# A change to a kernel

A Trainium2 kernel in raw Bass. Each change is traced through the code before it is run; then its result is given, and at the end why.

## The inputs

From the reference program:

~~~python
D_MODEL = 2048
BATCH = 1
SEQ = 256
DEPTH = 2
GRID_W = 64
CTX_LEN = 256
Q_BLOCK = 128
ROPE_THETA = 10000.0
EPS = 1e-6
ALPHA = (2 * DEPTH) ** 0.25
BETA = (8 * DEPTH) ** -0.25
N_EVEN = (DEPTH + 1) // 2
N_ODD = DEPTH // 2
CONV_WIDTH = D_MODEL // 2
CONV_SIZE = 3
MLA_HEADS = D_MODEL // 256
MLA_Q_RANK = 512
MLA_KV_RANK = 512
MLA_NOPE = 128
MLA_ROPE = 64
MLA_V = 128
MIX_EVEN = CONV_WIDTH + MLA_HEADS * MLA_V
EVEN_IN = 3 * CONV_WIDTH + MLA_Q_RANK + MLA_KV_RANK + MLA_ROPE + MIX_EVEN
GQA_HEAD_DIM = 128
GQA_HEADS = D_MODEL // GQA_HEAD_DIM
GQA_KV_HEADS = GQA_HEADS // 4
GQA_GROUP = GQA_HEADS // GQA_KV_HEADS
MIX_ODD = GQA_HEADS * GQA_HEAD_DIM
ODD_IN = MIX_ODD + 2 * GQA_KV_HEADS * GQA_HEAD_DIM + MIX_ODD
DEPTH_2 = 1
W_BRANCH = D_MODEL // 2
N_BRANCH = 3
NA_HEADS = 16
NA_HEAD_DIM = W_BRANCH // NA_HEADS
NA_WIN_H = 8
NA_WIN_W = 16
POOL_WINDOWS = (2, 4, 8, 16)
POOL_GROUPS = len(POOL_WINDOWS)
POOL_GROUP_DIM = W_BRANCH // POOL_GROUPS
RWKV_LORA = 64
def setup_inputs(seed=0):
    out = dict(first_inputs(seed))
    for name, value in second_inputs(seed + 1).items():
        if name != "x":
            out[name + "_2"] = value
    return out
def setup_inputs(seed=0):
    import zlib
    import numpy as np
    out = dict(_drawn_inputs(seed))
    spreads = {}
    factors = {'ctx': 8.0,
     'c_ctx': 4.717,
     'b_mod': 8.0,
     'a_q_norm': 8.0,
     'a_w_qb': 8.0,
     'a_kv_norm': 8.0,
     'a_w_kvb': 4.69,
     'c_w_in': 3.213,
     'c_q_norm': 8.0,
     'c_k_norm': 8.0,
     'c_w_out': 3.177,
     'norm_g_2': 3.87,
     'b_mod_2': 3.977,
     'na_rpb_2': 200.0,
     'pool_scale_2': 14.931,
     'rw_w2_2': 8.0,
     'rw_k_k_2': 128.843,
     'rw_k_a_2': 4.744,
     'rw_lnx_g_2': 64.0,
     'rw_lnx_b_2': 200.0}
    for name, (base, spread) in spreads.items():
        noise = np.random.default_rng([zlib.crc32(name.encode()), seed]).standard_normal(out[name].shape)
        drawn = base * np.exp(spread * noise) if base else spread * noise
        out[name] = jnp.asarray(drawn.astype(out[name].dtype))
    for name, factor in factors.items():
        out[name] = (out[name] * factor).astype(out[name].dtype)
    return out
~~~

## The kernel

This version passes the check below. Parts that the changes do not touch are left out, as marked.

~~~python
import math
from contextlib import ExitStack
import concourse.bass as bass
from concourse import mybir
F32 = mybir.dt.float32
ALU = mybir.AluOpType
ACT = mybir.ActivationFunctionType
AX = mybir.AxisListType.X
ds = bass.ds
P = 128
D = 2048
SEQ = 256
W = D // 2
KD = D // P
NCH = 512
# ... lines 16 to 25 left out
W_CHUNK = 64
HG = 4
N_LEVELS = 5
def padded_row(tb):
    return (tb // 2) * (SEQ + 2) + 1 + (tb % 2) * P
def all_dma(eng, pairs, sem):
# ... lines 32 to 34 left out
def seed(eng, *sems):
    for sem in sems:
        eng.sem_inc(sem, 1)
def wait(eng, sem, count):
    eng.wait_ge(sem, count + 1)
def gemm(nc, name, act_tile, KT, segments, kmap="kp", side=None):
# ... lines 41 to 43 left out
    with ExitStack() as st:
        wbuf = [st.enter_context(nc.sbuf_tensor(f"{name}_w{s}", [P, KT, NCH], F32)) for s in range(2)]
        stage = [st.enter_context(nc.sbuf_tensor(f"{name}_o{s}", [P, 4, NCH], F32)) for s in range(2)]
        ps = [st.enter_context(nc.psum_tensor(f"{name}_ps{s}", [P, 4, NCH], F32)) for s in range(2)]
# ... lines 48 to 56 left out
        def walk(eng, piece):
            uses, tiles, g = [0, 0], [0, 0], 0
            for seg in segments:
# ... lines 60 to 62 left out
                pairs = full // 2 if full >= 4 else 0
# ... lines 64 to 116 left out
def turn(nc, name, ident, tiles, width, out, norm=False, scale=None, shift=None):
# ... lines 118 to 121 left out
    with ExitStack() as st:
# ... lines 123 to 126 left out
        stat = st.enter_context(nc.sbuf_tensor(f"{name}_stat", [P, 4], F32))
        ps = [st.enter_context(nc.psum_tensor(f"{name}_ps{s}", [P, NCH], F32)) for s in range(4)]
        loaded = [nc.alloc_semaphore(f"{name}_loaded{s}") for s in range(2)]
        read_out = [nc.alloc_semaphore(f"{name}_read_out{s}") for s in range(2)]
        ready, turned, squared, rooted = [nc.alloc_semaphore(f"{name}_{s}")
# ... lines 132 to 143 left out
        def evict(eng, n, tb, part):
            for b in range(part, NB, 2):
                eng.wait_ge(turned, NB * n + b + 1)
# ... lines 147 to 155 left out
                last.then_inc(read_out[part], 1)
        @block.sync
        def _(sp):
            for n, tb, terms, s, loads, count in plan:
                if n >= 2:
                    sp.wait_ge(turned, NB * (n - 1))
                all_dma(sp, loads, loaded[s])
        @block.vector
        def _(v):
            for n, tb, terms, s, loads, count in plan:
# ... lines 166 to 173 left out
                if norm:
# ... lines 175 to 178 left out
                    v.tensor_scalar(stat[:, 1:2], stat[:, 0:1], 1.0 / width, EPS,
                                    ALU.mult, ALU.add).then_inc(squared, 1)
# ... lines 181 to 185 left out
                v.sem_inc(ready, 1)
# ... lines 187 to 195 left out
        def _(pe):
            per = [(NB + 1) // 2, NB // 2]
            for n, tb, terms, s, loads, count in plan:
                pe.wait_ge(ready, n + 1)
                for b in range(NB):
# ... lines 201 to 205 left out
                    mm.then_inc(turned, 1)
def columns(nc, name, ident, jobs):
    with ExitStack() as st:
# ... lines 209 to 211 left out
        ps = [st.enter_context(nc.psum_tensor(f"{name}_ps{n}", [P, P], F32)) for n in range(len(jobs))]
        loaded, added, turned = [nc.alloc_semaphore(f"{name}_{s}")
# ... lines 214 to 225 left out
        def _(v):
# ... lines 227 to 231 left out
            v.sem_inc(added, 1)
            for n, (rows, plus, o) in enumerate(jobs):
                v.wait_ge(turned, n + 1)
                v.tensor_copy(o, ps[n][:, :R[n]])
        @block.tensor
        def _(pe):
            pe.wait_ge(added, 1)
            for n in range(len(jobs)):
                pe.transpose(ps[n][:, :R[n]], a[n][:, :], ident[:R[n], :R[n]]).then_inc(turned, 1)
def add_and_norm(nc, name, tiles, gates, gain, bias, alpha, layer_norm):
    NG = len(gates)
    with ExitStack() as st:
# ... lines 244 to 247 left out
        stat = st.enter_context(nc.sbuf_tensor(f"{name}_stat", [P, 8], F32))
        vec_loaded, squared, rooted, normed = [nc.alloc_semaphore(f"{name}_{s}")
                                               for s in ("vec_loaded", "squared", "rooted", "normed")]
        loaded = [nc.alloc_semaphore(f"{name}_loaded{s}") for s in range(2)]
# ... lines 252 to 265 left out
        def _(v):
# ... lines 267 to 270 left out
            for n, (x, y, dst, g) in enumerate(tiles):
# ... lines 272 to 285 left out
                v.tensor_scalar(stat[:, 3:4], stat[:, 2:3], 1.0 / D, EPS, ALU.mult, ALU.add).then_inc(squared, 1)
# ... lines 287 to 303 left out
def rotate_heads(nc, name, items, cos_sin, gains=None):
# ... lines 305 to 307 left out
    def make(st):
# ... lines 309 to 312 left out
        stat = st.enter_context(nc.sbuf_tensor(f"{name}_stat", [P, 4, hmax], F32))
        half = st.enter_context(nc.sbuf_tensor(f"{name}_half", [P, hmax], F32))
        tables, squared, rooted, done, half_made = [nc.alloc_semaphore(f"{name}_{s}")
                                                    for s in ("tables", "squared", "rooted", "done", "half_made")]
        loaded = [nc.alloc_semaphore(f"{name}_loaded{s}") for s in range(2)]
# ... lines 318 to 322 left out
        def gpsimd_program(pool):
# ... lines 324 to 327 left out
            if gains:
                pool.memset(half[:, :], 0.5).then_inc(half_made, 1)
                pool.wait_ge(half_made, 1)
            for n, (arr, H, _d, tb, gl) in enumerate(items):
                if gains:
                    pool.wait_ge(squared, n + 1)
                    pool.tensor_tensor(stat[:, 2, :H], stat[:, 1, :H], half[:, :H], ALU.pow).then_inc(rooted, 1)
# ... lines 335 to 339 left out
        def vector_program(v):
            v.wait_ge(tables, 16 * n_tables)
            for n, (arr, H, _d, tb, gl) in enumerate(items):
# ... lines 343 to 345 left out
                if gains:
# ... lines 347 to 350 left out
                    v.tensor_scalar(stat[:, 1, :H], stat[:, 0, :H], 1.0 / d, EPS, ALU.mult, ALU.add).then_inc(squared, 1)
# ... lines 352 to 373 left out
                v.sem_inc(done, 1)
# ... lines 375 to 382 left out
def attention(nc, name, ident, loops, heads, q_tiles, parts, q_src, k_src, v_src, dv, out,
# ... lines 384 to 396 left out
    with ExitStack() as st:
        def sb(n, shape):
            return st.enter_context(nc.sbuf_tensor(f"{name}_{n}", shape, F32))
# ... lines 400 to 403 left out
        mk = sb("mask", [P, q_tiles, 2 * P]) if bias else None
# ... lines 405 to 409 left out
        ps = [st.enter_context(nc.psum_tensor(f"{name}_ps{b}", [P, NCH], F32)) for b in range(8)]
# ... lines 411 to 432 left out
        def _(sp):
            seed(sp, qk_loaded, v_loaded, bias_loaded, mask_loaded, transposed, t_copied, scored, maxed, exped,
                 p_turned, p_copied, summed, scaled, out_free)
            if bias:
                sp.dma_start(mk[:, :, :], mask.rearrange("(t p) k -> p t k", p=P)).then_inc(mask_loaded, 16)
# ... lines 438 to 447 left out
        def _(pe):
            def body(o, i, it):
                wait(pe, qk_loaded, it * n_qk + n_qk)
                wait(pe, p_copied, it * UN)
                pe.sem_inc(fence, 1)
# ... lines 453 to 538 left out
        def _(pool):
            def body(o, i, it):
# ... lines 541 to 544 left out
                pool.sem_inc(out_free, 1)
            bodies(pool, body)
def short_conv(nc, name, proj, conv_w, out):
    def make(st):
# ... lines 549 to 553 left out
        loaded = [nc.alloc_semaphore(f"{name}_loaded{s}") for s in range(2)]
# ... lines 555 to 587 left out
def partial_mods(nc, name, cond, jobs):
    pairs = 3 * D // NCH // 2
    def make(st):
        wbuf = [st.enter_context(nc.sbuf_tensor(f"{name}_w{s}", [P, KD, NCH], F32)) for s in range(2)]
        acc = [st.enter_context(nc.sbuf_tensor(f"{name}_acc{s}", [P, 2, NCH], F32)) for s in range(2)]
        loaded, ready, acc_stored, acc_free = [[nc.alloc_semaphore(f"{name}_{n}{s}") for s in range(2)]
                                               for n in ("loaded", "ready", "acc_stored", "acc_free")]
        def gpsimd_program(pool):
# ... lines 596 to 599 left out
            for j, (w, cset, out) in enumerate(jobs):
                def body(i, more):
                    for s in range(2):
                        pool.wait_ge(ready[s], i + (j * pairs + 1))
# ... lines 604 to 607 left out
                        pool.wait_ge(acc_stored[s], i * 16 + 16 * (j * pairs + 1))
                        pool.sem_inc(acc_free[s], 1)
# ... lines 610 to 614 left out
        def vector_program(v):
            for j, (w, cset, out) in enumerate(jobs):
                with v.Fori(0, pairs) as i:
                    for s in range(2):
                        wait(v, acc_free[s], i + j * pairs)
                        v.wait_ge(loaded[s], i * 16 + 16 * (j * pairs + 1))
# ... lines 621 to 628 left out
                        v.sem_inc(ready[s], 1)
        return vector_program, gpsimd_program
    return make
def sum_mods(nc, name, jobs):
    NC = 3 * D // NCH
    with ExitStack() as st:
        ones = st.enter_context(nc.sbuf_tensor(f"{name}_ones", [P, 1], F32))
        part = [st.enter_context(nc.sbuf_tensor(f"{name}_part{s}", [P, 3 * D], F32)) for s in range(2)]
        row = [st.enter_context(nc.sbuf_tensor(f"{name}_row{s}", [1, 3 * D], F32)) for s in range(2)]
        ps = [st.enter_context(nc.psum_tensor(f"{name}_ps{b}", [1, NCH], F32)) for b in range(8)]
        made, summed, copied = [nc.alloc_semaphore(f"{name}_{s}") for s in ("made", "summed", "copied")]
        loaded, stored = [[nc.alloc_semaphore(f"{name}_{n}{s}") for s in range(2)] for n in ("loaded", "stored")]
        block = st.enter_context(nc.Block())
        @block.sync
        def _(sp):
            for n, (src, dst) in enumerate(jobs):
                if n >= 2:
                    sp.wait_ge(summed, NC * (n - 1))
                sp.dma_start(part[n % 2][:, :], src).then_inc(loaded[n % 2], 16)
# ... lines 648 to 674 left out
def pooling(nc, name, proj, mix, pool_w, pool_scale, out):
    G, GD = 4, W // 4
    with ExitStack() as st:
# ... lines 678 to 683 left out
        ps = [st.enter_context(nc.psum_tensor(f"{name}_ps{b}", [P, 2, GD], F32)) for b in range(G)]
        py = [st.enter_context(nc.psum_tensor(f"{name}_py{b}", [P, 2, GD], F32)) for b in range(G)]
        loaded, pooled, copied, mapped, scaled, stored = [
            nc.alloc_semaphore(f"{name}_{s}") for s in ("loaded", "pooled", "copied", "mapped", "scaled", "stored")]
# ... lines 688 to 725 left out
NH, HD = 16, 64
F_A, F_B, F_K, F_BH, F_KH, F_WC, F_V, F_R = range(8)
def rwkv_mix(nc, name, proj, I, rw):
    mixed, feat = rw["mixed"], rw["feat"]
    def make(st):
        def sb(n, shape):
            return st.enter_context(nc.sbuf_tensor(f"{name}_{n}", shape, F32))
        z = [sb(f"z{j}", [P, 3, W]) for j in range(3)]
        vec, kk, stat, half = sb("vec", [P, 4, W]), sb("kk", [P, W]), sb("stat", [P, 4, NH]), sb("half", [P, NH])
        vec_loaded, loaded, squared, rooted, done, stored, half_made = [nc.alloc_semaphore(f"{name}_{s}") for s in (
            "vec_loaded", "loaded", "squared", "rooted", "done", "stored", "half_made")]
        def gpsimd_program(pool):
            pool.memset(half[:, :], 0.5).then_inc(half_made, 1)
            pool.wait_ge(half_made, 1)
            n_loads = n_stores = 0
            for n in range(4):
# ... lines 742 to 749 left out
                pool.tensor_tensor(stat[:, 1, :], stat[:, 0, :], half[:, :], ALU.pow).then_inc(rooted, 1)
# ... lines 751 to 755 left out
        def vector_program(v):
            v.wait_ge(vec_loaded, 64)
            for n in range(4):
# ... lines 759 to 772 left out
                v.tensor_reduce(stat[:, 0, :], z[1][:, 1, :].rearrange("p (h c) -> p h c", h=NH), AX,
                                ALU.add).then_inc(squared, 1)
# ... lines 775 to 784 left out
def rwkv_features(nc, name, ident, proj, I, C, rw, spare):
    feat, bonus = rw["feat"], rw["bonus"]
    with ExitStack() as st:
        def sb(n, shape):
            return st.enter_context(nc.sbuf_tensor(f"{name}_{n}", shape, F32))
        vec = sb("vec", [P, 6, W])
        lora_w = sb("lora_w", [P, 2, W])
        sums = sb("sums", [P, 2, 4, P])
# ... lines 793 to 799 left out
        ps = [st.enter_context(nc.psum_tensor(f"{name}_ps{b}", [P, W], F32)) for b in range(4)]
        loaded = [nc.alloc_semaphore(f"{name}_loaded{s}") for s in range(2)]
# ... lines 802 to 830 left out
        def _(v):
            v.wait_ge(vec_loaded, n_vec)
            def add_biases(step):
# ... lines 834 to 838 left out
                v.sem_inc(pre_biased, 1)
            for n in range(4):
# ... lines 841 to 844 left out
                for d in range(2):
# ... lines 846 to 883 left out
                    v.sem_inc(feats_done, 1)
        @block.tensor
        def _(pe):
            pe.wait_ge(vec_loaded, n_vec)
            for n in range(4):
                wait_loaded(pe, n)
                pe.wait_ge(exps_ready, 2 * n)
                pe.transpose(ps[2][:, 0:P], lora[n % 2][:, :], ident).then_inc(lora_turned, 1)
# ... lines 892 to 907 left out
        def _(act):
            for n in range(4):
# ... lines 910 to 913 left out
                act.sem_inc(lora_ready, 1)
                for d in range(2):
# ... lines 916 to 920 left out
                    act.sem_inc(gates_ready, 1)
# ... lines 922 to 931 left out
                    act.sem_inc(exps_ready, 1)
        @block.gpsimd
        def _(pool):
            for n in range(4):
                rows = slice(n * P, (n + 1) * P)
                for d in range(2):
                    pool.wait_ge(feats_done, 2 * n + d + 1)
                    o = outs[d]
                    jobs = [(feat[d, f, rows, :], o[:, f, :]) for f in range(6)]
                    if n < 2:
                        jobs.append((feat[d, F_R, rows, :], o[:, 6, :]))
                        if d == 1:
                            jobs.append((bonus[rows, :], work[:, 2, :]))
                    all_dma(pool, jobs, stored[d])
            for d in range(2):
                pool.wait_ge(stored[d], n_stored(4, d))
def rwkv_scan(nc, name, ident, C, rw):
    feat, scan = rw["feat"], rw["scan"]
    GW = HG * HD
# ... lines 951 to 968 stand in the diff
        pe_done, dve_done, act_done, pool_done, y_stored, y_free = [
            [nc.alloc_semaphore(f"{name}_{s}{d}") for d in range(2)]
            for s in ("pe_done", "dve_done", "act_done", "pool_done", "y_stored", "y_free")]
        block = st.enter_context(nc.Block())
        steps = [([2, 3, 0, 1][s], [3, 2, 1, 0][s], s >= 2) for s in range(4)]
# ... lines 974 to 982 stand in the diff
        sem_of = {"pe": pe_done, "dve": dve_done, "act": act_done, "pool": pool_done}
        total = {e: sum(len(stages(e, s[2])) for s in steps) for e in sem_of}
# ... lines 985 to 992 stand in the diff
            seed(sp, tables)
            for d in range(2):
                seed(sp, *raw_loaded[d], pe_done[d], dve_done[d], act_done[d], pool_done[d], y_free[d])
            sp.dma_start(masks[:, :, :, :], C["masks"].rearrange("d i s t -> s d i t")).then_inc(tables, 16)
            sp.dma_start(eye2[:, :], C["eye2"]).then_inc(tables, 16)
            groups = NH // HG
            def load(d, s, g):
                tf, tr, lat = steps[s]
                r = (tf, tr)[d] * P
                nf = 8 if lat else 7
                sp.dma_start(raw[s % 2][d][:, :nf, :],
                             feat[d, :nf, r:r + P, ds(g * GW, GW)].rearrange("f t c -> t f c")
                             ).then_inc(raw_loaded[d][s % 2], 16)
            def body(g, more):
                for s, to in ((0, (2, g)), (1, (3, g))) + (((2, (0, g + 1)), (3, (1, g + 1))) if more else ()):
                    for d in range(2):
                        after(sp, d, "pe", g, s, "chain2")
                        sp.sem_inc(fences[1], 1)
                        after(sp, d, "pool", g, s, "dg")
                        sp.sem_inc(fences[1], 1)
# ... lines 1013 to 1022 left out
        def _(pe):
            def head(t, h, j):
                b = 64 * (h % 2)
                return t[b:b + 64, 2 * j + h // 2, :]
            def turned(d, g, s, lat):
                loaded(pe, d, g, s)
                if s == 0:
                    wait(pe, dve_done[d], g * total["dve"])
                    wait(pe, act_done[d], g * total["act"])
                else:
                    after(pe, d, "dve", g, s - 1, "m2")
                    after(pe, d, "act", g, s - 1, "y" if steps[s - 1][2] else "outer")
                for j, f in enumerate((F_A, F_B, F_K, F_R)[:4 if lat else 3]):
                    for p in range(2):
                        mm = pe.transpose(ps[d][j // 2][:, 2 * (j % 2) + p, :], raw[s % 2][d][:, f, p * P:(p + 1) * P], ident)
                mm.then_inc(pe_done[d], 1)
# ... lines 1039 to 1060 stand in the diff
                    after(pe, d, "act", g, s, "av")
# ... lines 1062 to 1108 stand in the diff
                    after(pe, d, "dve", g, s, "pm" if i == 0 else "m1")
                    pe.sem_inc(fences[0], 1)
                    c = (d + i) % 2
                    a, b = slice(64 * c, 64 * c + 64), slice(64 * (1 - c), 64 * (1 - c) + 64)
                    for h in range(HG):
                        mm = pe.matmul(ps[d][0][b, h, i * HD:(i + 1) * HD], pm[d][a, h, :], m[d][a, h, :],
                                       start=True, stop=True)
                    mm.then_inc(pe_done[d], 1)
                return f
# ... lines 1118 to 1134 stand in the diff
            with pe.Fori(0, NH // HG) as g:
                for s, (tf, tr, lat) in enumerate(steps):
                    for stage in stages("pe", lat):
                        for d in range(2):
                            run[stage](d, g, s, lat)
        @block.vector
        def _(v):
            wait(v, tables, 32)
            def ft_(d, g, s, lat):
                after(v, d, "pe", g, s, "turned")
# ... lines 1145 to 1176 stand in the diff
            def pm_(d, g, s, lat):
                after(v, d, "pe", g, s, "outer")
                after(v, d, "pool", g, s, "dg")
                v.tensor_tensor(pm[d][:, :, :], ps[d][1][:, :, :HD], dg[d][:, :, :], ALU.add).then_inc(dve_done[d], 1)
            def m_(i):
                def f(d, g, s, lat):
                    after(v, d, "pe", g, s, f"chain{i + 1}")
                    if i == 0:
                        after(v, d, "act", g, s, "outer")
                    c = (d + i) % 2
                    b = slice(64 * (1 - c), 64 * (1 - c) + 64)
# ... lines 1188 to 1194 stand in the diff
                v.drain()
                for d in range(2):
                    v.memset(m[d][:, :, :], 0.0)
                v.drain()
                for s, (tf, tr, lat) in enumerate(steps):
                    for stage in stages("dve", lat):
                        for d in range(2):
                            run[stage](d, g, s, lat)
        @block.scalar
        def _(act):
            def copies(name_of_product, pairs):
                def f(d, g, s, lat):
                    after(act, d, "pe", g, s, name_of_product)
                    for dst, src in pairs(d, lat):
                        act.activation(dst, src, ACT.Copy)
                    act.drain()
                    act.sem_inc(act_done[d], 1)
                return f
            def y(d, g, s, lat):
                after(act, d, "pe", g, s, "y")
                wait(act, y_free[d], g * 2 + (s - 2))
# ... lines 1216 to 1228 stand in the diff
                        for d in range(2):
                            run[stage](d, g, s, lat)
# ... lines 1231 to 1237 stand in the diff
                        after(pool, d, "dve", g, s, "at")
                        pool.tensor_tensor(tm[d][:, :, :], tm[d][:, :, :], eye, ALU.add)
                        pool.tensor_tensor(tmt[d][:, :, :], tmt[d][:, :, :], eye, ALU.add).then_inc(pool_done[d], 1)
                    for k in levels:
                        for d in range(2):
                            pool.tensor_tensor(lt[d][:, k - 1, :, :], at[d][:, :, :], mask(d, FIRST + k),
                                               ALU.mult).then_inc(pool_done[d], 1)
# ... lines 1245 to 1252 stand in the diff
                            after(pool, d, "act", g, s, "y")
                            pool.dma_start(scan[d, r:r + P, ds(g * GW, GW)],
                                           yo[d][:, :, :].rearrange("p h c -> p (h c)")).then_inc(y_stored[d], 16)
                        for d in range(2):
                            pool.wait_ge(y_stored[d], g * 32 + 16 * (s - 1))
                            pool.sem_inc(y_free[d], 1)
def rwkv_readout(nc, name, rw, I, out):
    def make(st):
        def sb(n, shape):
            return [st.enter_context(nc.sbuf_tensor(f"{name}_{n}{s}", shape, F32)) for s in range(2)]
        y, y2, bo, stat = sb("y", [P, W]), sb("y2", [P, W]), sb("bonus", [P, W]), sb("stat", [P, 5, NH])
        affine = st.enter_context(nc.sbuf_tensor(f"{name}_affine", [P, 2, W], F32))
        loaded, squared, rooted, done, stored = [nc.alloc_semaphore(f"{name}_{s}") for s in (
            "loaded", "squared", "rooted", "done", "stored")]
        half = st.enter_context(nc.sbuf_tensor(f"{name}_half", [P, NH], F32))
        half_made = nc.alloc_semaphore(f"{name}_half_made")
        def gpsimd_program(pool):
            pool.memset(half[:, :], 0.5).then_inc(half_made, 1)
# ... lines 1271 to 1276 left out
            for t in range(2):
                pool.wait_ge(squared, t + 1)
                pool.tensor_tensor(stat[t][:, 3, :], stat[t][:, 2, :], half[:, :], ALU.pow).then_inc(rooted, 1)
# ... lines 1280 to 1282 left out
        def vector_program(v):
            v.wait_ge(loaded, 16 * 8)
            for t in range(2):
                yt, zt, s = y[t][:, :], y2[t][:, :], stat[t]
                y3, z3 = [a.rearrange("p (h c) -> p h c", h=NH) for a in (yt, zt)]
                v.tensor_tensor(yt, yt, zt, ALU.add)
                v.drain()
                v.tensor_reduce(s[:, 0, :], y3, AX, ALU.add)
# ... lines 1291 to 1299 left out
                v.tensor_scalar(s[:, 2, :], s[:, 0, :], 1.0 / HD, LNX_EPS, ALU.mult, ALU.add).then_inc(squared, 1)
# ... lines 1301 to 1309 left out
                v.tensor_tensor(yt, yt, bo[t][:, :], ALU.add).then_inc(done, 1)
# ... lines 1311 to 1316 left out
def build(nc, I, C, result, kind="Internal", upto=99):
# ... lines 1318 to 1343 left out
    with ExitStack() as st:
        ident_t = st.enter_context(nc.sbuf_tensor("ident", [P, P], F32))
        turned = st.enter_context(nc.sbuf_tensor("turned", [P, KD * 4 * P], F32))
# ... lines 1347 to 1349 left out
        ident = ident_t[:, :]
        def xt(T, base=0):
# ... lines 1352 to 1355 left out
        with ExitStack() as s2:
            raw = s2.enter_context(nc.sbuf_tensor("cond_raw", [P, 2, 2, KD], F32))
            zero = s2.enter_context(nc.sbuf_tensor("zero", [4, 4096], F32))
            loaded, zeroed, stored = [nc.alloc_semaphore(n) for n in ("cond_loaded", "zeroed", "zeros_stored")]
# ... lines 1360 to 1502 left out
        attention(nc, "att_h", ident, (1, 8), 2, 2, (64,),
# ... lines 1504 to 1508 left out
                  mask=C["na_mask"])
# ... lines 1510 to 1532 left out
        turn(nc, "merged", ident, [(tb, [(rows(branch[b], tb), rows(merge, tb)[:, b * D:(b + 1) * D]) for b in range(3)])
# ... lines 1534 to 1542 left out
def constants(np):
    f = np.float32
    C = {"ident": np.eye(P, dtype=f)}
    t = np.arange(SEQ)
    pos = (np.floor(t / 64).astype(f), (t % 64).astype(f))
    for d in (64, 128):
        half = d // 4
        inv = (f(10000.0) ** (-np.arange(half, dtype=f) / f(half))).astype(f)
        c, s = [], []
        for p in pos:
            ang = p[:, None] * inv[None, :]
            c += [np.cos(ang), np.cos(ang)]
            s += [-np.sin(ang), np.sin(ang)]
        C[f"rope{d}"] = np.stack([np.concatenate(c, 1), np.concatenate(s, 1)]).astype(f)
    col = t % 64
    start = np.clip(col - 8, 0, 48)
    seen = (col[None, :] >= start[:, None]) & (col[None, :] < start[:, None] + 16)
    C["na_mask"] = np.where(seen, f(0), f(NEG_INF)).astype(f)
    mix = np.zeros((4, SEQ, SEQ), np.float64)
    for g, win in enumerate((2, 4, 8, 16)):
        for q in range(SEQ):
            lo, hi = max(q - win // 2, 0), min(q + win // 2, SEQ)
            mix[g, lo:hi, q] = 1.0 / (hi - lo)
            mix[g, q, q] -= 1.0
    C["pool_mix"] = mix.astype(f)
    i = np.arange(P)
    same = (i[:, None] // W_CHUNK) == (i[None, :] // W_CHUNK)
    before, upto = i[:, None] < i[None, :], i[:, None] <= i[None, :]
# ... lines 1571 to 1583 stand in the diff
def kernel(**inputs):
    import numpy as np
    import concourse.bacc as _bacc
    from concourse.bass_utils import run_bass_kernel_spmd as _run
    nc = _bacc.Bacc("TRN2", target_bir_lowering=False, num_devices=1)
    arrays, I, C = {}, {}, {}
    for name in _INS:
        arrays[f"in_{name}"] = np.ascontiguousarray(inputs[name])
        I[name] = nc.dram_tensor(f"in_{name}", arrays[f"in_{name}"].shape, F32, kind="ExternalInput").ap()
    made = constants(np)
    rpb = np.asarray(inputs["na_rpb_2"])[0]
    t = np.arange(SEQ)
    row, col = t // 64, t % 64
    dr = row[None, :] - row[:, None] + 7
    dc = np.clip(col[None, :] - col[:, None] + 15, 0, 30)
    made["na_bias"] = np.ascontiguousarray(rpb[:, dr, dc])
    for name, a in made.items():
        arrays[f"const_{name}"] = a
        C[name] = nc.dram_tensor(f"const_{name}", a.shape, F32, kind="ExternalInput").ap()
# ... lines 1603 to 1606 left out
~~~

## The check

Each version is built for the chip and then run in the instruction-level simulator with its race detector on. The run must end, and the outputs must be finite and agree with the reference within bounds. A version can fail by a data race, a semaphore race, a deadlock, NaN or inf, wrong values, a read of memory that it has not written, or a refusal by the build. The simulator fills memory that was never written with NaN and refuses most reads of bytes that still belong to an earlier tile. The race detector takes semaphore waits and drains, with what follows from them, as order. Queue order serves between TensorE's matmuls and transposes, except in the row-tile case below; on another engine it does not order a compute instruction's write after an earlier compute instruction's read, whatever the distance. It also counts as data races, when nothing orders them, two engines on one PSUM bank and 32-partition quadrant, reads included; two matmuls from different row tiles of one tiling mode into one bank and quadrant; and two Pool instructions in which different Q7 cores both read or both write the same 16 partitions, the cores being counted from each operand's start partition. A wait on an engine's compute instruction covers its earlier compute instructions. Most reads of SBUF or PSUM bytes last written under another tensor's name are refused, padding included.

## Change 1, to the kernel above

~~~diff
--- before.py
+++ after.py
@@ -951,18 +951,19 @@
     with ExitStack() as st:
         def sb(n, shape):
             return [st.enter_context(nc.sbuf_tensor(f"{name}_{n}{d}", shape, F32)) for d in range(2)]
-        masks = st.enter_context(nc.sbuf_tensor(f"{name}_masks", [P, 2, N_LEVELS + 4, P], F32))
+        masks = st.enter_context(nc.sbuf_tensor(f"{name}_masks", [P, 2, N_LEVELS + 4, HD], F32))
         eye2 = st.enter_context(nc.sbuf_tensor(f"{name}_eye2", [P, HD], F32))
         raw = [sb(f"raw{s}_", [P, 8, GW]) for s in range(2)]
         ft = sb("ft", [P, 8, P])
-        at, akt, rbt, rkt = sb("at", [P, HG, P]), sb("akt", [P, HG, P]), sb("rbt", [P, HG, P]), sb("rkt", [P, HG, P])
-        lt = sb("lt", [P, N_LEVELS, HG, P])
-        tm, tmt, y1 = sb("tm", [P, HG, P]), sb("tmt", [P, HG, P]), sb("y1", [P, HG, P])
+        at, akt, rbt, rkt = [sb(n, [P, HG, HD]) for n in ("at", "akt", "rbt", "rkt")]
+        lt = sb("lt", [P, N_LEVELS, HG, HD])
+        tm, tmt, y1 = sb("tm", [P, HG, HD]), sb("tmt", [P, HG, HD]), sb("y1", [P, HG, HD])
         av = sb("av", [P, HG, HD])
         tz = sb("tz", [P, HG, P])
         pm, m0, q = sb("pm", [P, HG, HD]), sb("m0", [P, HG, HD]), sb("q", [P, HG, HD])
         dg, m, yo = sb("dg", [P, HG, HD]), sb("m", [P, HG, HD]), sb("yo", [P, HG, HD])
-        ps = [[st.enter_context(nc.psum_tensor(f"{name}_ps{d}{b}", [P, HG, P], F32)) for b in range(4)] for d in range(2)]
+        pairs = [[st.enter_context(nc.psum_tensor(f"{name}_ps{d}{b}", [P, 2, HG, P], F32)) for b in "ab"] for d in range(2)]
+        ps = [[pairs[d][b // 2][:, b % 2, :, :] for b in range(4)] for d in range(2)]
         tables = nc.alloc_semaphore(f"{name}_tables")
         fences = [nc.alloc_semaphore(f"{name}_fence{n}") for n in range(2)]
         raw_loaded = [[nc.alloc_semaphore(f"{name}_raw_loaded{d}{s}") for s in range(2)] for d in range(2)]
@@ -974,9 +975,9 @@
         levels = range(1, N_LEVELS + 1)
         def stages(eng, lat):
             return {
-                "pe": ["turned", "products"] + ["rb"] * lat + ["av"] + [f"{a}{k}" for k in levels for a in ("half", "level")]
+                "pe": ["turned", "products", "av"] + [f"{a}{k}" for k in levels for a in ("half", "level")]
                 + ["tz", "outer", "chain1"] + ["y"] * lat + ["chain2"],
-                "dve": ["ft", "at", "ak"] + ["rbt"] * lat + [f"level{k}" for k in levels] + ["pm", "m1", "m2"],
+                "dve": ["ft", "at", "ak"] + [f"level{k}" for k in levels] + ["pm", "m1", "m2"],
                 "act": ["ft", "av"] + [f"half{k}" for k in levels] + ["tz", "outer"] + ["y"] * lat,
                 "pool": ["eye"] + [f"lt{k}" for k in levels] + ["dg"],
             }[eng]
@@ -985,8 +986,17 @@
         def after(eng, d, who, g, s, stage):
             n = sum(len(stages(who, x[2])) for x in steps[:s]) + stages(who, steps[s][2]).index(stage) + 1
             wait(eng, sem_of[who][d], g * total[who] + n)
-        def mask(d, i, hs=HG):
-            return masks[:, d, i, :].unsqueeze(1).broadcast_to([P, hs, P])
+        def mask(d, i):
+            return masks[:, d, i, :].unsqueeze(1).broadcast_to([P, HG, HD])
+        def half_bank(d, b, o):
+            return ps[d][b][:, 2 * o:2 * o + 2, :].rearrange("p a (b c) -> p (a b) c", c=HD)
+        chunks = [slice(0, HD), slice(HD, P)]
+        def product(d, b, o):
+            return pairs[d][b][:, :, o, :].rearrange("p e (a c) -> p e a c", c=HD)
+        def by_parity(t):
+            return t.rearrange("p (a e) c -> p e a c", e=2)
+        def mask_by_parity(d, i):
+            return masks[:, d, i, :].unsqueeze(1).unsqueeze(1).broadcast_to([P, 2, HG // 2, HD])
         STRICT, UPTO, FIRST, FIRST_T = 0, 1, 2, N_LEVELS + 3
         @block.sync
         def _(sp):
@@ -1039,22 +1049,20 @@
             def products(d, g, s, lat):
                 after(pe, d, "dve", g, s, "ft")
                 after(pe, d, "act", g, s, "ft")
-                for b, o, x, y in ((2, 0, 1, 0), (2, 2, 0, 1), (0, 0, 2, 0)) + (((0, 2, 2, 3),) if lat else ()):
-                    for h in range(HG):
-                        mm = pe.matmul(ps[d][b + h % 2][:, o + h // 2, :], head(ft[d], h, x), head(ft[d], h, y),
-                                       start=True, stop=True)
-                mm.then_inc(pe_done[d], 1)
-            def rb(d, g, s, lat):
-                after(pe, d, "dve", g, s, "at")
-                for h in range(HG):
-                    mm = pe.matmul(ps[d][2 + h % 2][:, h // 2, :], head(ft[d], h, 1), head(ft[d], h, 3),
-                                   start=True, stop=True)
+                pe.sem_inc(fences[0], 1)
+                for b, o, x, y in ((1, 0, 1, 0), (1, 1, 0, 1), (0, 0, 2, 0)) + (((0, 1, 2, 3), (1, 2, 1, 3)) if lat else ()):
+                    for hp in range(0, HG, 2):
+                        for h, c in ((hp, 0), (hp + 1, 1), (hp, 1), (hp + 1, 0)):
+                            mm = pe.matmul(product(d, b, o)[chunks[c], h % 2, h // 2, :], head(ft[d], h, x)[:, chunks[c]],
+                                           head(ft[d], h, y)[:, chunks[c]], start=True, stop=True)
                 mm.then_inc(pe_done[d], 1)
             def av_(d, g, s, lat):
                 after(pe, d, "dve", g, s, "ak")
+                pe.sem_inc(fences[0], 1)
                 for h in range(HG):
-                    mm = pe.matmul(ps[d][0][:, h, :HD], akt[d][:, h, :], raw[s % 2][d][:, F_V, h * HD:(h + 1) * HD],
-                                   start=True, stop=True)
+                    for c in chunks:
+                        mm = pe.matmul(half_bank(d, 0, 0)[c, h, :], akt[d][c, h, :],
+                                       raw[s % 2][d][c, F_V, h * HD:(h + 1) * HD], start=True, stop=True)
                 mm.then_inc(pe_done[d], 1)
             def half(k):
                 def f(d, g, s, lat):
@@ -1062,47 +1070,57 @@
                     after(pe, d, "pool", g, s, f"lt{k}")
                     if k > 1:
                         after(pe, d, "dve", g, s, f"level{k - 1}")
+                    pe.sem_inc(fences[0], 1)
                     for h in range(HG):
-                        mm = pe.matmul(ps[d][0][:, h, :], lt[d][:, k - 1, h, :], tm[d][:, h, :], start=True, stop=True)
+                        for c in chunks:
+                            mm = pe.matmul(half_bank(d, 0, 0)[c, h, :], lt[d][c, k - 1, h, :], tm[d][c, h, :],
+                                           start=True, stop=True)
                     mm.then_inc(pe_done[d], 1)
                 return f
             def level(k):
                 def f(d, g, s, lat):
                     after(pe, d, "act", g, s, f"half{k}")
-                    if k == 1 and lat:
-                        after(pe, d, "dve", g, s, "rbt")
+                    pe.sem_inc(fences[0], 1)
                     if k < N_LEVELS:
                         for h in range(HG):
-                            pe.matmul(ps[d][1][:, h, :], tmt[d][:, h, :], y1[d][:, h, :], start=True, stop=True)
+                            for c in chunks:
+                                pe.matmul(half_bank(d, 1, 0)[c, h, :], tmt[d][c, h, :], y1[d][c, h, :],
+                                          start=True, stop=True)
                     for h in range(HG):
-                        mm = pe.matmul(ps[d][3][:, h, :], y1[d][:, h, :], tmt[d][:, h, :], start=True, stop=True)
+                        for c in chunks:
+                            mm = pe.matmul(half_bank(d, 3, 0)[c, h, :], y1[d][c, h, :], tmt[d][c, h, :],
+                                           start=True, stop=True)
                     mm.then_inc(pe_done[d], 1)
                 return f
             def tz_(d, g, s, lat):
                 after(pe, d, "dve", g, s, f"level{N_LEVELS}")
-                for h in range(HG):
-                    pe.matmul(ps[d][0][:, h, :HD], tmt[d][:, h, :], raw[s % 2][d][:, F_A, h * HD:(h + 1) * HD],
-                              start=True, stop=True)
-                    mm = pe.matmul(ps[d][0][:, h, HD:], tmt[d][:, h, :], av[d][:, h, :], start=True, stop=True)
+                pe.sem_inc(fences[0], 1)
+                for part in range(2):
+                    for h in range(HG):
+                        for c in chunks:
+                            x = av[d][c, h, :] if part else raw[s % 2][d][c, F_A, h * HD:(h + 1) * HD]
+                            mm = pe.matmul(ps[d][0][c, h, part * HD:(part + 1) * HD], tmt[d][c, h, :], x,
+                                           start=True, stop=True)
                 mm.then_inc(pe_done[d], 1)
             def outer(d, g, s, lat):
                 after(pe, d, "act", g, s, "tz")
                 pe.sem_inc(fences[0], 1)
                 x = raw[s % 2][d]
-                for c in range(2):
-                    a, b = slice(64 * c, 64 * c + 64), slice(64 * (1 - c), 64 * (1 - c) + 64)
+                for h in range(HG):
+                    ch = slice(h * HD, (h + 1) * HD)
+                    for a in chunks:
+                        pe.matmul(ps[d][1][a, h, :HD], tz[d][a, h, :HD], x[a, F_BH, ch], start=True, stop=True)
+                    for a, b in (chunks, chunks[::-1]):
+                        pe.matmul(ps[d][3][b, h, :HD], x[a, F_BH, ch], tz[d][a, h, HD:], start=True, stop=False)
+                    for a, b in (chunks, chunks[::-1]):
+                        mm = pe.matmul(ps[d][3][b, h, :HD], x[a, F_KH, ch], x[a, F_V, ch], start=False, stop=True)
+                if lat:
                     for h in range(HG):
                         ch = slice(h * HD, (h + 1) * HD)
-                        pe.matmul(ps[d][1][a, h, :HD], tz[d][a, h, :HD], x[a, F_BH, ch], start=True, stop=True)
-                        pe.matmul(ps[d][3][b, h, :HD], x[a, F_BH, ch], tz[d][a, h, HD:], start=True, stop=False)
-                        mm = pe.matmul(ps[d][3][b, h, :HD], x[a, F_KH, ch], x[a, F_V, ch], start=False, stop=True)
-                if lat:
-                    for c in range(2):
-                        a = slice(64 * c, 64 * c + 64)
-                        for h in range(HG):
-                            ch = slice(h * HD, (h + 1) * HD)
-                            pe.matmul(ps[d][2][a, h, :HD], tz[d][:, h, :HD], rbt[d][:, h, a], start=True, stop=False)
-                            mm = pe.matmul(ps[d][2][a, h, :HD], x[:, F_R, ch], ident[:, a], start=False, stop=True)
+                        for a in chunks:
+                            pe.matmul(ps[d][2][a, h, :HD], tz[d][a, h, :HD], rbt[d][a, h, :], start=True, stop=False)
+                        for a in chunks:
+                            mm = pe.matmul(ps[d][2][a, h, :HD], x[a, F_R, ch], ident[a, a], start=False, stop=True)
                 mm.then_inc(pe_done[d], 1)
             def chain(i):
                 def f(d, g, s, lat):
@@ -1118,17 +1136,17 @@
             def y(d, g, s, lat):
                 after(pe, d, "dve", g, s, "m1")
                 after(pe, d, "act", g, s, "outer")
+                pe.sem_inc(fences[0], 1)
                 for h in range(HG):
-                    o = ps[d][1][:, h, :HD]
-                    pe.matmul(o, rbt[d][:, h, :], tz[d][:, h, HD:], start=True, stop=False, skip_group_check=True)
-                    pe.matmul(o, rkt[d][:, h, :], raw[s % 2][d][:, F_V, h * HD:(h + 1) * HD], start=False, stop=False,
-                              skip_group_check=True)
-                    for c in range(2):
-                        a = slice(64 * c, 64 * c + 64)
-                        mm = pe.matmul(ps[d][1][a, h, :HD], q[d][a, h, :], m[d][a, h, :], start=False, stop=True,
-                                       skip_group_check=True)
+                    ch = slice(h * HD, (h + 1) * HD)
+                    for a in chunks:
+                        pe.matmul(ps[d][1][a, h, :HD], rbt[d][a, h, :], tz[d][a, h, HD:], start=True, stop=False)
+                    for a in chunks:
+                        pe.matmul(ps[d][1][a, h, :HD], rkt[d][a, h, :], raw[s % 2][d][a, F_V, ch], start=False, stop=False)
+                    for a in chunks:
+                        mm = pe.matmul(ps[d][1][a, h, :HD], q[d][a, h, :], m[d][a, h, :], start=False, stop=True)
                 mm.then_inc(pe_done[d], 1)
-            run = {"turned": turned, "products": products, "rb": rb, "av": av_, "tz": tz_, "outer": outer,
+            run = {"turned": turned, "products": products, "av": av_, "tz": tz_, "outer": outer,
                    "chain1": chain(0), "chain2": chain(1), "y": y}
             for k in levels:
                 run[f"half{k}"], run[f"level{k}"] = half(k), level(k)
@@ -1145,32 +1163,25 @@
                 v.tensor_copy(ft[d][:, 0:4, :], ps[d][0][:, :, :]).then_inc(dve_done[d], 1)
             def at_(d, g, s, lat):
                 after(v, d, "pe", g, s, "products")
-                for e in range(2):
-                    a_t, a = ps[d][2 + e][:, 0:2, :], ps[d][2 + e][:, 2:4, :]
-                    v.tensor_tensor(at[d][:, e::2, :], a_t, mask(d, STRICT, 2), ALU.mult)
-                    v.tensor_tensor(tmt[d][:, e::2, :], a_t, mask(d, FIRST, 2), ALU.mult)
-                    v.tensor_tensor(tm[d][:, e::2, :], a, mask(d, FIRST_T, 2), ALU.mult)
+                a_t, a = product(d, 1, 0), product(d, 1, 1)
+                v.tensor_tensor(by_parity(at[d]), a_t, mask_by_parity(d, STRICT), ALU.mult)
+                v.tensor_tensor(by_parity(tmt[d]), a_t, mask_by_parity(d, FIRST), ALU.mult)
+                v.tensor_tensor(by_parity(tm[d]), a, mask_by_parity(d, FIRST_T), ALU.mult)
                 v.drain()
                 v.sem_inc(dve_done[d], 1)
             def ak(d, g, s, lat):
-                for e in range(2):
-                    v.tensor_tensor(akt[d][:, e::2, :], ps[d][e][:, 0:2, :], mask(d, STRICT, 2), ALU.mult)
-                    if lat:
-                        v.tensor_tensor(rkt[d][:, e::2, :], ps[d][e][:, 2:4, :], mask(d, UPTO, 2), ALU.mult)
-                v.drain()
-                v.sem_inc(dve_done[d], 1)
-            def rbt_(d, g, s, lat):
-                after(v, d, "pe", g, s, "rb")
-                for e in range(2):
-                    v.tensor_tensor(rbt[d][:, e::2, :], ps[d][2 + e][:, 0:2, :], mask(d, UPTO, 2), ALU.mult)
+                v.tensor_tensor(by_parity(akt[d]), product(d, 0, 0), mask_by_parity(d, STRICT), ALU.mult)
+                if lat:
+                    v.tensor_tensor(by_parity(rkt[d]), product(d, 0, 1), mask_by_parity(d, UPTO), ALU.mult)
+                    v.tensor_tensor(by_parity(rbt[d]), product(d, 1, 2), mask_by_parity(d, UPTO), ALU.mult)
                 v.drain()
                 v.sem_inc(dve_done[d], 1)
             def level(k):
                 def f(d, g, s, lat):
                     after(v, d, "pe", g, s, f"level{k}")
                     if k < N_LEVELS:
-                        v.tensor_tensor(tm[d][:, :, :], tm[d][:, :, :], ps[d][1][:, :, :], ALU.add)
-                    v.tensor_tensor(tmt[d][:, :, :], tmt[d][:, :, :], ps[d][3][:, :, :], ALU.add)
+                        v.tensor_tensor(tm[d][:, :, :], tm[d][:, :, :], half_bank(d, 1, 0), ALU.add)
+                    v.tensor_tensor(tmt[d][:, :, :], tmt[d][:, :, :], half_bank(d, 3, 0), ALU.add)
                     v.drain()
                     v.sem_inc(dve_done[d], 1)
                 return f
@@ -1188,7 +1199,7 @@
                     v.tensor_tensor(m[d][b, :, :], ps[d][0][b, :, i * HD:(i + 1) * HD], m0[d][b, :, :],
                                     ALU.add).then_inc(dve_done[d], 1)
                 return f
-            run = {"ft": ft_, "at": at_, "ak": ak, "rbt": rbt_, "pm": pm_, "m1": m_(0), "m2": m_(1)}
+            run = {"ft": ft_, "at": at_, "ak": ak, "pm": pm_, "m1": m_(0), "m2": m_(1)}
             for k in levels:
                 run[f"level{k}"] = level(k)
             with v.Fori(0, NH // HG) as g:
@@ -1216,13 +1227,13 @@
                 act.activation(yo[d][:, :, :], ps[d][1][:, :, :HD], ACT.Copy).then_inc(act_done[d], 1)
             run = {
                 "ft": copies("turned", lambda d, lat: [(ft[d][:, 4:8 if lat else 6, :], ps[d][1][:, 0:4 if lat else 2, :])]),
-                "av": copies("av", lambda d, lat: [(av[d][:, :, :], ps[d][0][:, :, :HD])]),
+                "av": copies("av", lambda d, lat: [(av[d][:, :, :], half_bank(d, 0, 0))]),
                 "tz": copies("tz", lambda d, lat: [(tz[d][:, :, :], ps[d][0][:, :, :])]),
                 "outer": copies("outer", lambda d, lat: [(m0[d][:, :, :], ps[d][3][:, :, :HD])]
                                 + ([(q[d][:, :, :], ps[d][2][:, :, :HD])] if lat else [])),
                 "y": y}
             for k in levels:
-                run[f"half{k}"] = copies(f"half{k}", lambda d, lat: [(y1[d][:, :, :], ps[d][0][:, :, :])])
+                run[f"half{k}"] = copies(f"half{k}", lambda d, lat: [(y1[d][:, :, :], half_bank(d, 0, 0))])
             with act.Fori(0, NH // HG) as g:
                 for s, (tf, tr, lat) in enumerate(steps):
                     for stage in stages("act", lat):
@@ -1231,7 +1242,7 @@
         @block.gpsimd
         def _(pool):
             wait(pool, tables, 32)
-            eye = ident.unsqueeze(1).broadcast_to([P, HG, P])
+            eye = eye2[:, :].unsqueeze(1).broadcast_to([P, HG, HD])
             with pool.Fori(0, NH // HG) as g:
                 for s, (tf, tr, lat) in enumerate(steps):
                     for d in range(2):
@@ -1245,8 +1256,7 @@
                     for d in range(2):
                         loaded(pool, d, g, s)
                         pool.tensor_tensor(dg[d][:, :, :], raw[s % 2][d][:, F_WC, :].rearrange("p (h c) -> p h c", h=HG),
-                                           eye2[:, :].unsqueeze(1).broadcast_to([P, HG, HD]),
-                                           ALU.mult).then_inc(pool_done[d], 1)
+                                           eye, ALU.mult).then_inc(pool_done[d], 1)
                     if lat:
                         for d in range(2):
                             r = (tf, tr)[d] * P
@@ -1571,13 +1581,13 @@
     rate = -math.exp(-0.5)
     C["sums"] = np.stack([np.stack([same * m * rate for m in (b, u, ~u, np.ones_like(u))])
                           for b, u in ((before, upto), (before.T, upto.T))]).astype(f)
-    masks = []
+    masks, h = [], i[:W_CHUNK]
     for b, u in ((before, upto), (before.T, upto.T)):
-        levels = []
+        b, u, levels = b[:W_CHUNK, :W_CHUNK], u[:W_CHUNK, :W_CHUNK], []
         for k in range(N_LEVELS + 1):
-            lo, hi = (i // 2 ** k), (i // 2 ** (k + 1))
+            lo, hi = (h // 2 ** k), (h // 2 ** (k + 1))
             levels.append((hi[:, None] == hi[None, :]) & (lo[:, None] != lo[None, :]) & b)
-        masks.append(np.stack([same & b, same & u] + levels + [levels[0].T]))
+        masks.append(np.tile(np.stack([b, u] + levels + [levels[0].T]), (1, 2, 1)))
     C["masks"] = np.stack(masks).astype(f)
     C["eye2"] = np.concatenate([np.eye(HD, dtype=f)] * 2)
     return C
~~~

### Trace

**Step 1. Hunks in order.**
1. Allocation: `masks`, `at/akt/rbt/rkt`, `lt`, `tm/tmt/y1` shrink from a last dimension of 128 to 64. Four PSUM tensors `[P, 2, HG, P]` replace eight, and `ps` becomes views.
2. `stages`: "rb" leaves PE and "rbt" leaves DVE.
3. Helpers: `mask`, `half_bank`, `chunks`, `product`, `by_parity`, `mask_by_parity`.
4. PE `products`: 64x64 blocks, the rb product included. `rb` goes, and `av_` is chunked.
5. PE `half`, `level`, `tz_`, `outer`: chunked, with fences. The "rbt" wait goes.
6. PE `y`: chunked, `skip_group_check` removed.
7. DVE `at_`, `ak`: one four-dimensional instruction for both parities; `level` reads `half_bank`. `rbt` is made in `ak`.
8. ACT `av` and `half` sources become `half_bank`.
9. Pool `eye` becomes `eye2`.
10. `constants`: masks are 64 wide, tiled over two chunks.

**Step 2. PSUM layout.** One tensor is 2·4·128·4 = 4096 bytes, two banks; four tensors fill eight banks. `ps[d][b] = pairs[d][b // 2][:, b % 2]` makes b = 0..3 one 2048-byte bank each. `product(d, b, o)` indexes `pairs[d][b]`, so b = 1 means banks 2 and 3, with e choosing the bank and o the 128-column slot. `half_bank(d, b, 0)` is slots 0 and 1 seen as four 64-column heads. SBUF only shrinks.

**Step 3. Do row tiles meet in `products`?** `head` starts at partition `64 * (h % 2)`, so head 0 is on row tile 0 and head 1 on row tile 64. Outputs go to `h % 2`, so row tile 0 reaches only the even bank and row tile 64 only the odd one. The four trips of hp = 0 are (0,c0), (1,c1), (0,c1), (1,c0); hp = 2 repeats them at a = 1. No bank receives two row tiles here.

**Step 4. Row tiles in the chunked stages.** In `av_`, `half`, `level`, `tz_` and `y` the operands start at c and the output at c, so each quadrant pair has one row tile. In `outer`, bank 3 is written at b from row a with `(chunks, chunks[::-1])`: row 0 to output 64, row 64 to output 0, for both BH and KH. That crosses `level`'s row assignment in bank 3, so is `level5` finished first? `outer` waits on act "tz", which follows PE tz, which waits on dve "level5", which waits on PE level5. Semaphores order the pair. Likewise `half1` in bank 0 follows av through act "av", and av follows the products through dve "ak". Bank 2 in the latent steps was last written by products, far behind the same chain.

**Step 5. Chain stages in bank 0.** For d = 0, chain1 goes row 0 to output 64 and chain2 row 64 to output 0. The quadrants differ. tz's writes there are passed by act "tz" before `outer`, and chain1 also waits on dve "pm", which follows `outer`.

**Step 6. Accumulation bits.** For `outer`, bank 3, h = 0: start at quadrants 64–127, start at 0–63, then one addition to each; h = 1 starts only afterwards. The Trainium skill's PSUM page says a `first_mm` clears the bank only over the quadrants written, and that groups in different quadrants are independent. So the second start leaves the first group's bits set. In `y` there are two starts, two middles, two stops per head, again disjoint quadrants. Each group now starts and stops over the same 64 partitions, where formerly a 128-partition start was closed by two halves. That mismatch is gone along with its `skip_group_check`; the exact group check is not printed.

**Step 7. Removed waits.** PE `rb` waited on "at" because it overwrote slots 0 and 1 of banks 2 and 3. It now writes slot 2 (columns 256–383) within `products`, disjoint from slots 0 and 1, so nothing is overwritten. The dropped "rbt" wait protected bank 3 before level1. `ak` reads slot 2, then `v.drain()` and `sem_inc`; av waits on "ak", act "av" follows, half1 waits on it, and level1 waits on act "half1". DVE's read of bank 3 therefore ends before level1. `outer`, a reader of `rbt`, sits behind the same chain.

**Step 8. Stage counts.** PE non-latent: 3 + 10 + 3 + 1 = 17; latent adds y, 18. DVE is 3 + 5 + 3 = 11 in every step, and the emitters each increment once. Both `run` dictionaries lack the dropped names and nothing calls `after` on "rb" or "rbt". `total` is computed from `stages`. Fences are only incremented in the printed lines.

**Step 9. Reuse between steps.** s = 0 to 1: `turned` waits on dve "m2" and act "outer". s = 2 to 3: act "y" instead. At g + 1, s = 0, the full totals are waited for. `at`, `rbt`, `akt` are rewritten after PE products of the new step, later than every old PE reader. Pool rewrites `tm` and `lt` after dve "at", the same chain.

**Step 10. DVE operands.** `by_parity(at[d])` has steps e = 64, a = 128, c = 1: partition plus three dimensions. The skill's DVE scalar-operand page describes the two-tensor layout as three 3-D patterns, and its SBUF page counts the partition separately as active channels. The output fits on that reading. PSUM input: e = 512, with a and c contiguous; it crosses two banks. Only one tensor input is in PSUM. `t.rearrange` is called on the tensor itself, not on a `[:, :, :]` view. No printed line calls it so on an SBUF handle, but the documented form `tensor.rearrange(...)` allows it.

**Step 11. DVE against PE.** While `at_` and `ak` read all four banks of d, PE's next stage of that d is av, held on "ak"; ACT's is held on PE av. The other direction has its own four banks.

**Step 12. Values.** Masks: `np.tile(..., (1, 2, 1))` gives (9, 128, 64), and N_LEVELS + 4 = 9. Partition 64 + r reads row r, the diagonal block of the second chunk. Old masks were zero across chunks: `same` for STRICT and UPTO, and `hi` blocks of at most 64 for levels. Dropped blocks were zero, and tm/tmt stay block diagonal. `eye2` supplies the identity per chunk, and Pool waits for 32 on `tables`. `x[a, F_R, ch]` with `ident[a, a]` gives R transposed for chunk a, as the 128-row product did. `y1`, `lt`, `tz`, `av` are fully written before reads.

**Step 13. Weighing.** No fault was found. The riskiest new access is level1's write to bank 3 after DVE's slot 2 read without the "rbt" wait; `after(pe, d, "dve", g, s, "ak")` in `av_` closes it. Residual doubt lies in whether two open groups on different quadrants are accepted, and in `rearrange` on a handle. The forecast is a pass.

Verdict before the run: it passes the check (chance of passing: 86 in 100).

### Result

The version passed the check.

## Why change 1 passed

A near version failed with a data race:

~~~text
PsumBankConflict: PSUM bank conflict (core 0): PE WRITE(scan_ps02) and the earlier PE WRITE(scan_ps02) both use PSUM bank 2, partitions 64-95, and nothing orders them: the earlier instruction is PE instruction #4886 and engine PE is only synchronized with PE instructions through #4878. PSUM collision: two Tensor Engine matmuls from different row tiles (stationary operands at SBUF partitions 64 and 0, tiling mode 64x64) write the same PSUM bank quadrant (partitions 64-127 and 64-127) without ordering. The PE array runs different row tiles of one tiling mode concurrently; on trn2 this is NRT error 1004 (PSUM_COLLISION) at 4 or more fp32 columns per matmul and silently wrong sums at 1-2 columns [cut]
~~~

From that version to this one (the hunks that bear on the fault; 4 others are left out):

~~~diff
--- before.py
+++ after.py
@@ -963,5 +963,6 @@
         pm, m0, q = sb("pm", [P, HG, HD]), sb("m0", [P, HG, HD]), sb("q", [P, HG, HD])
         dg, m, yo = sb("dg", [P, HG, HD]), sb("m", [P, HG, HD]), sb("yo", [P, HG, HD])
-        ps = [[st.enter_context(nc.psum_tensor(f"{name}_ps{d}{b}", [P, HG, P], F32)) for b in range(4)] for d in range(2)]
+        pairs = [[st.enter_context(nc.psum_tensor(f"{name}_ps{d}{b}", [P, 2, HG, P], F32)) for b in "ab"] for d in range(2)]
+        ps = [[pairs[d][b // 2][:, b % 2, :, :] for b in range(4)] for d in range(2)]
         tables = nc.alloc_semaphore(f"{name}_tables")
         fences = [nc.alloc_semaphore(f"{name}_fence{n}") for n in range(2)]
@@ -991,4 +992,10 @@
             return ps[d][b][:, 2 * o:2 * o + 2, :].rearrange("p a (b c) -> p (a b) c", c=HD)
         chunks = [slice(0, HD), slice(HD, P)]
+        def product(d, b, o):
+            return pairs[d][b][:, :, o, :].rearrange("p e (a c) -> p e a c", c=HD)
+        def by_parity(t):
+            return t.rearrange("p (a e) c -> p e a c", e=2)
+        def mask_by_parity(d, i):
+            return masks[:, d, i, :].unsqueeze(1).unsqueeze(1).broadcast_to([P, 2, HG // 2, HD])
         STRICT, UPTO, FIRST, FIRST_T = 0, 1, 2, N_LEVELS + 3
         @block.sync
@@ -1043,12 +1050,14 @@
                 after(pe, d, "dve", g, s, "ft")
                 after(pe, d, "act", g, s, "ft")
-                for b, o, x, y in ((2, 0, 1, 0), (2, 1, 0, 1), (0, 0, 2, 0)) + (((0, 1, 2, 3), (3, 0, 1, 3)) if lat else ()):
+                pe.sem_inc(fences[0], 1)
+                for b, o, x, y in ((1, 0, 1, 0), (1, 1, 0, 1), (0, 0, 2, 0)) + (((0, 1, 2, 3), (1, 2, 1, 3)) if lat else ()):
                     for hp in range(0, HG, 2):
                         for h, c in ((hp, 0), (hp + 1, 1), (hp, 1), (hp + 1, 0)):
-                            mm = pe.matmul(half_bank(d, b, o)[chunks[c], h, :], head(ft[d], h, x)[:, chunks[c]],
+                            mm = pe.matmul(product(d, b, o)[chunks[c], h % 2, h // 2, :], head(ft[d], h, x)[:, chunks[c]],
                                            head(ft[d], h, y)[:, chunks[c]], start=True, stop=True)
                 mm.then_inc(pe_done[d], 1)
             def av_(d, g, s, lat):
                 after(pe, d, "dve", g, s, "ak")
+                pe.sem_inc(fences[0], 1)
                 for h in range(HG):
                     for c in chunks:
@@ -1151,15 +1164,15 @@
             def at_(d, g, s, lat):
                 after(v, d, "pe", g, s, "products")
-                a_t, a = half_bank(d, 2, 0), half_bank(d, 2, 1)
-                v.tensor_tensor(at[d][:, :, :], a_t, mask(d, STRICT), ALU.mult)
-                v.tensor_tensor(tmt[d][:, :, :], a_t, mask(d, FIRST), ALU.mult)
-                v.tensor_tensor(tm[d][:, :, :], a, mask(d, FIRST_T), ALU.mult)
+                a_t, a = product(d, 1, 0), product(d, 1, 1)
+                v.tensor_tensor(by_parity(at[d]), a_t, mask_by_parity(d, STRICT), ALU.mult)
+                v.tensor_tensor(by_parity(tmt[d]), a_t, mask_by_parity(d, FIRST), ALU.mult)
+                v.tensor_tensor(by_parity(tm[d]), a, mask_by_parity(d, FIRST_T), ALU.mult)
                 v.drain()
                 v.sem_inc(dve_done[d], 1)
             def ak(d, g, s, lat):
-                v.tensor_tensor(akt[d][:, :, :], half_bank(d, 0, 0), mask(d, STRICT), ALU.mult)
+                v.tensor_tensor(by_parity(akt[d]), product(d, 0, 0), mask_by_parity(d, STRICT), ALU.mult)
                 if lat:
-                    v.tensor_tensor(rkt[d][:, :, :], half_bank(d, 0, 1), mask(d, UPTO), ALU.mult)
-                    v.tensor_tensor(rbt[d][:, :, :], half_bank(d, 3, 0), mask(d, UPTO), ALU.mult)
+                    v.tensor_tensor(by_parity(rkt[d]), product(d, 0, 1), mask_by_parity(d, UPTO), ALU.mult)
+                    v.tensor_tensor(by_parity(rbt[d]), product(d, 1, 2), mask_by_parity(d, UPTO), ALU.mult)
                 v.drain()
                 v.sem_inc(dve_done[d], 1)
~~~

The easiest place to break was `products`. `head` takes operands from partition `64 * (h % 2)`, so even heads run on row tile 0 and odd heads on row tile 64, and nothing orders the matmuls within the stage. `product(d, b, o)[chunks[c], h % 2, h // 2, :]` keeps them apart: `h % 2` chooses the bank. Row tile 0 reaches only banks 0 and 2 of a direction, row tile 64 only 1 and 3.

The near version wrote `half_bank(d, b, o)[chunks[c], h, :]`, with all heads in one bank. Its order (hp+1, 1), then (hp, 1), puts row tiles 64 and 0 into partitions 64-127 of `scan_ps02`. That fits the message's "stationary operands at SBUF partitions 64 and 0". The message gives no source lines, so this pair is likely rather than proven.

The deciding rule stands in the message and in the Trainium skill's PSUM page: different row tiles of one tiling mode may not write one bank and quadrant unordered.

The pair tensors `[P, 2, HG, P]` let DVE read both parities in one instruction. Within one bank and quadrant, later stages change row tile only behind semaphores, such as act "tz" before `outer`. The printed hunks of the near diff also add `pe.sem_inc(fences[0], 1)` in `products` and `av_`; what those alone prevent was not run.

On a chip. No chip run of this version is shown, and a pass in the simulator leaves that open.

The trace in hindsight. The forecast was right. Step 3 decided it: it ran the four trips of hp = 0 and showed one row tile per bank, which is exactly what the near version lacked. Steps 4 and 5 closed the later changes of row tile through semaphores. Step 13 called level1's write to bank 3 the riskiest access; its closing line is real, but the near version's run points at `products`. Step 9 left out that the reader of `at` is Pool, in the `lt` stages; `half` waits on each `lt{k}`, which closes it. The pass settles for the build and simulator both doubts left open: groups open on different quadrants, and `rearrange` on a tensor handle. Step 6 noted that the exact group check is not printed.

To carry over. When matmuls are cut into 64-row pieces, list for each one the operands' start partition and the output's bank and quadrant. Two different row tiles of one tiling mode must not meet unordered in one bank and quadrant: a semaphore chain or an explicit drain between them, or separate banks or quadrants, keeps them apart.
